# A change to a kernel

A Trainium2 kernel in raw Bass. Each change is traced through the code before it is run; then its result is given, and at the end why.

## The inputs

From the reference program:

~~~python
D_MODEL = 1024
BATCH = 1
SEQ = 1024
DEPTH = 1
DEC_BATCH = 8
DEC_SEQ = 8
PAST_LEN = 2048
PAGE_SIZE = 128
HEAD_DIM = 64
DSW_GROUPS = ((128, 1), (512, 4), (2048, 16))
DSW_HPG = 4
DSW_HEADS = DSW_HPG * len(DSW_GROUPS)
DSW_WIDTH = DSW_HEADS * HEAD_DIM
DSW_OUT = DSW_HPG * HEAD_DIM
SB_HEADS = 8
SB_WIDTH = SB_HEADS * HEAD_DIM
SB_BIAS_INIT = -6.0
MEM_LEN = 256
MEM_HEADS = 4
MEM_WIDTH = MEM_HEADS * HEAD_DIM
D_FF = 4 * D_MODEL
IN_WIDTH = 3 * DSW_WIDTH + 3 * SB_WIDTH + 2 * D_MODEL
REL_BUCKETS = 32
REL_MAX_DIST = 2048
Q_BLOCK = 128
EPS = 1e-6
NEG_INF = -1e30
POOL_NUM, POOL_DEN = 5, 4
kernel_name = 'hybrid_dilated_stickbreaking_decoder_step'
~~~

The reference program's inputs, by name, type and shape:

~~~text
x_prompt: float32 [1, 1024, 1024]
x_sample: float32 [8, 8, 1024]
mem_prompt: float32 [1, 256, 1024]
cache_win1_k: float32 [1, 8, 128, 4, 64]
cache_win1_v: float32 [1, 8, 128, 4, 64]
cache_win2_k: float32 [1, 8, 512, 4, 64]
cache_win2_v: float32 [1, 8, 512, 4, 64]
cache_win3_k: float32 [1, 8, 2048, 4, 64]
cache_win3_v: float32 [1, 8, 2048, 4, 64]
cache_sb_k: float32 [1, 160, 128, 8, 64]
cache_sb_v: float32 [1, 160, 128, 8, 64]
cache_mem_k: float32 [1, 8, 256, 4, 64]
cache_mem_v: float32 [1, 8, 256, 4, 64]
page_table: int32 [8, 16]
norm_mix: float32 [1, 1024]
w_in: float32 [1, 1024, 5888]
w_branch_a: float32 [1, 256, 1024]
w_branch_b: float32 [1, 512, 1024]
w_out: float32 [1, 1024, 1024]
rel_bias: float32 [32, 12]
sb_bias: float32 [1, 8]
norm_cross: float32 [1, 1024]
norm_mem: float32 [1, 1024]
w_cq: float32 [1, 1024, 256]
w_ck: float32 [1, 1024, 256]
w_cv: float32 [1, 1024, 256]
w_co: float32 [1, 256, 1024]
norm_mlp: float32 [1, 1024]
w_up: float32 [1, 1024, 4096]
w_down: float32 [1, 4096, 1024]
norm_final: float32 [1024]
~~~

## The kernel

This version passes the check below. Parts that the changes do not touch are left out, as marked.

~~~python
from contextlib import ExitStack
import numpy as np
import concourse.bass as bass
from concourse import mybir
F32 = mybir.dt.float32
F32R = mybir.dt.float32r
I32 = mybir.dt.int32
ALU = mybir.AluOpType
ACT = mybir.ActivationFunctionType
AX = mybir.AxisListType
P = 128
D = 1024
KT = D // P
SEQ = 1024
NB = 8
NQ = 8
TOK = SEQ + NB * NQ
TT = SEQ // P + 1
HD = 64
# ... lines 20 to 22 left out
SBH = 8
SBW = SBH * HD
MEM = 256
PAGES = 16
# ... lines 27 to 34 left out
def bucket_runs(dil):
# ... lines 36 to 41 left out
    for m in range(1, NTAPS + 1):
        if m == NTAPS or b[m] != b[start]:
            runs.append((start, m, int(b[start])))
# ... lines 45 to 48 left out
def hybrid_decoder_kernel(nc, ins, outs, scratch):
    (x_prompt, x_sample, mem_prompt, w1k, w1v, w2k, w2v, w3k, w3v, sbk, sbv, memk, memv, page_table,
# ... lines 51 to 59 left out
    REACH = [min(w // P + 1, SEQ // P) for w, _ in GROUPS]
# ... lines 61 to 65 left out
    def slot(key, parts):
        slot_of[key] = len(slots)
        slots.append(parts)
# ... lines 69 to 111 left out
    unit_no = {k: i for i, (k, _) in enumerate(units)}
    count = {"a": 0, "v": 0}
    emptied = []
    for _, e in units:
        count[e] += 1
        emptied.append((e, count[e]))
    NEWK = NB * NQ
    SAMPLE_KEYS = [P, 512, 1024]
    WINW = sum(SAMPLE_KEYS) + 3 * NEWK
    sm = [("sw", h) for h in range(2)]
    sm += [("pw", h, t) for h in range(HPG) for t in range(SEQ // P)]
    sm += [("sx", h) for h in range(2)]
    sm += [("px", h, t) for h in range(HPG) for t in range(SEQ // P)]
    sm_no = {k: i for i, k in enumerate(sm)}
    def blocks(u):
        k = sm[u]
# ... lines 128 to 133 left out
    def width(u):
        return sum(w for _, _, w in blocks(u))
    def quads(u):
        b = blocks(u)
        return [b[i:i + 4] for i in range(0, len(b), 4)]
    quad_base = [0]
    for u in range(len(sm)):
        quad_base.append(quad_base[-1] + len(quads(u)))
# ... lines 142 to 154 stand in the diff
    def lo_of(s):
        return max(0, s[3] * P - s[2] * 512)
    def span(s):
        return 512 - lo_of(s) if s[0] == "p" else 256 if s[2] >= 0 else NEWK
    def rows(s):
        return NEWK if s[0] == "s" and s[2] < 0 else P
    def diagonal(s):
        return s[0] == "p" and s[3] >= 4 * s[2]
    with ExitStack() as ctx:
        def sb(name, shape, dt=F32):
            return ctx.enter_context(nc.sbuf_tensor(name, shape, dt))
# ... lines 166 to 170 left out
        RX = sb("RX", [P, KT * TOK])
# ... lines 172 to 196 left out
        sbb = sb("sbb", [P, SBH])
        brow = sb("brow", [1, 4, 64])
        newmask = sb("newmask", [NEWK, NB, SBH, NQ])
        qbb = sb("qbb", [P, 4, NB, 16])
        mx = sb("mx", [P, len(sm), 3])
        nm = sb("nm", [P, len(sm)])
        Zs = sb("Zs", [P, len(sm)])
        rz = sb("rz", [P, len(sm)])
        pg = sb("pg", [1, NB * PAGES], I32)
        early = ExitStack()
        def sb_in(stack, name, shape, dt=F32):
            return stack.enter_context(nc.sbuf_tensor(name, shape, dt))
        RH = sb_in(early, "RH", [P, KT * TOK])
        RQ = sb_in(early, "RQ", [P, 19968])
# ... lines 211 to 223 left out
        qblk = cut(RO, 2 * TOK + 2048, 6, NB, 32)
# ... lines 225 to 230 left out
        TsN = cut(RO, 2 * TOK + 2048 + 6 * NB * 32, 2, 3, NEWK)
# ... lines 232 to 246 left out
        bsel = cut(RQ, LN + 4164, 2, NB)
# ... lines 248 to 251 left out
        KR, VR = 4, 8
        kpg = cut(RQ, 8 * TOK + TT * SBW, KR, SBW)
        vpg = cut(RQ, 8 * TOK + TT * SBW + KR * SBW, VR, SBW)
        zb = cut(RX, 0, 3, 512)
# ... lines 256 to 258 left out
        ab = cut(RX, 4224, 3, 512)
# ... lines 260 to 269 left out
        qcb = cut(RQ, 10752, 2, NB, 32)
# ... lines 271 to 340 left out
        s_kp = [sem(f"k_page_landed{i}") for i in range(KR)]
        s_vp = [sem(f"v_page_landed{i}") for i in range(VR)]
        s_bkt = sem("page_keys_turned")
# ... lines 344 to 346 left out
        s_bz = sem("sb_scores_clamped")
        s_bl = sem("sb_log_ready")
        s_bsp = sem("sb_softplus_ready")
        s_bR = sem("sb_running_sum_ready")
        s_bc = sem("sb_exponent_ready")
        s_ba = sem("sb_weights_ready")
        s_bam = sem("sb_weights_masked")
        s_bv = sem("sb_values_added")
# ... lines 355 to 423 left out
        def chunk_free(eng, n):
            kind, v = chunk_freed[n]
            eng.wait_ge(s_kt if kind == "k" else s_vu, v)
        outs_b = [i for i in range(NS) if i in last_of.values()]
        out_no = {i: n for n, i in enumerate(outs_b)}
        norm_order = [0, 3, 1, 2, 4]
        V_ROW_STORES = 2 * 5
        def p_of(u):
            kind = sm[u][0]
            return pS if kind == "sw" else pP[:, u % 3, :] if kind == "pw" else pX[:, u % 3, :]
        def sb_bank(i):
            return bank((0, 1, 2, 5)[i % 4])
        samples = [u for u, k in enumerate(sm) if k[0][0] == "s"]
        sample_no = {u: i for i, u in enumerate(samples)}
        def quad_evacuate(eng, copy, u, j):
# ... lines 439 to 444 left out
            n = quads(u)[j][0][2]
            runs = [(x, w) for x, (_, _, w) in enumerate(quads(u)[j])]
# ... lines 447 to 457 left out
        for i, s in enumerate(steps):
# ... lines 459 to 464 left out
        for i, s in enumerate(steps):
            c = chain_of(s)
            before_of.append(seen[c][0] if c in seen else None)
            place_of.append(seen[c][1] + 1 if c in seen else 0)
# ... lines 469 to 473 left out
        def out_before(i):
            s = steps[i]
# ... lines 476 to 482 left out
        def _(sp):
            def weights(key):
                i = slot_of[key]
                if i >= RING:
                    before = slot_keys[i - RING]
                    if before in split_no:
                        sp.wait_ge(s_wl, split_no[before] + 1)
                    else:
                        sp.wait_ge(s_lin, slot_end[before])
                at = 0
                for src, k, n in slots[i]:
                    dst = ring[:, i % RING, at:at + k * n].rearrange("p (k n) -> p k n", k=k)
                    sp.dma_start(dst, src).then_inc(s_w[i % RING], 16)
                    at += k * n
            def x_tile(i):
                if i >= 2:
                    sp.wait_ge(s_xt, i - 1)
# ... lines 500 to 505 left out
                sp.dma_start(xn[0:src.shape[0], i % 2, :], src).then_inc(s_x[i % 2], 16)
            sp.dma_start(pg[:, :], page_table.rearrange("(o b) p -> o (b p)", o=1)).then_inc(s_pg, 16)
# ... lines 508 to 514 left out
            sp.wait_ge(s_nv, turn_base[("va", 2)] + 5)
            sp.wait_ge(s_kout[0], 2 * 32)
            sp.wait_ge(s_kout[1], 32)
            for n, (_, hf, kv, b, part) in enumerate(wchunks):
                if n >= 3:
                    chunk_free(sp, n - 3)
                q = 4 * hf + b
                if part == 0:
                    sp.dma_start(kvw[:, n % 3, 0:GW],
                                 win_cache[kv][0, q].rearrange("k h d -> k (h d)")).then_inc(s_kv[n % 3], 16)
                    sp.dma_start(kvw[:, n % 3, GW:5 * GW],
                                 win_cache[2 + kv][0, q].rearrange("(p r) h d -> p (r h d)", r=4)).then_inc(s_kv[n % 3], 16)
                else:
                    r0 = 4 * (part - 1)
                    src = win_cache[4 + kv][0, q].rearrange("(p r) h d -> p r (h d)", r=16)[:, r0:r0 + 4, :]
                    sp.dma_start(kvw[:, n % 3, 0:4 * GW].rearrange("p (r f) -> p r f", r=4), src).then_inc(s_kv[n % 3], 32)
            sp.wait_ge(s_rep, 16 * 3 * HPG)
            sp.wait_ge(s_oe, 2)
            for h in range(HPG):
                if h >= 1:
                    sp.wait_ge(s_Sr, sm_no[("pw", h - 1, 7)] + 1)
                for g in range(3):
                    copy = line_copies[g * HPG + h]
                    src = bass.AP(tensor=copy.tensor, offset=copy.offset + P - 1,
                                  ap=[[max(LINE) - 1, P], [1, REACH[g] * P]])
                    sp.dma_start(Th[:, SEG[g]:SEG[g + 1]], src).then_inc(s_T, 16)
            for name in ("qb", "kb", "vb"):
                for s in range(2):
                    weights((name, s))
# ... lines 544 to 561 stand in the diff
                x_tile(TT + t)
            for s in range(4):
                for name in ("ga", "gb", "br"):
                    weights((name, s))
            for s in range(4):
                weights(("wo", s))
# ... lines 568 to 571 left out
            unit_emptied(sp, ("wo", KT - 1))
            for n in range(NWC, len(chunks)):
                _, hf, kv, b, _ = chunks[n]
                if n >= NWC + 2:
                    chunk_free(sp, n - 2)
                sp.dma_start(chunk_buf(n),
# ... lines 578 to 583 left out
        def _(gp):
            chain = [0]
            def link(ins):
                chain[0] += 1
                ins.then_inc(s_gp, 1)
                gp.wait_ge(s_gp, chain[0])
# ... lines 590 to 593 left out
            with nc.allow_non_contiguous_dma(reason="small transposed inputs"):
                gp.dma_start(relT, rel_bias.rearrange("b h -> h b")).then_inc(s_small, 16)
                for i, g in enumerate((norm_mix, norm_cross, norm_mlp, norm_mem)):
                    gp.dma_start(gains[:, i, :], g[0].rearrange("(k p) -> p k", p=P)).then_inc(s_small, 16)
                gp.dma_start(gains[:, 4, :], norm_final.rearrange("(k p) -> p k", p=P)).then_inc(s_small, 16)
                gp.dma_start(sbb[:, :], sb_bias[0:1, :].to_broadcast([P, SBH])).then_inc(s_small, 16)
            link(nc.gpsimd.memset(ones[:, :], 1.0))
            link(nc.gpsimd.memset(negones[:, :], -1.0))
            link(nc.gpsimd.memset(ident[:, :], 0.0))
            link(nc.gpsimd.affine_select(out=ident[:, :], in_=ident[:, :], compare_op=ALU.not_equal, fill=1.0, base=0,
                                         pattern=[[-1, P]], channel_multiplier=1))
            link(nc.gpsimd.affine_select(out=negtri[:, :], in_=negones[:, :], compare_op=ALU.is_ge, fill=0.0, base=0,
                                         pattern=[[-1, P]], channel_multiplier=1))
            link(nc.gpsimd.affine_select(out=below[:, :], in_=ones[:, :], compare_op=ALU.is_gt, fill=0.0, base=0,
                                         pattern=[[1, P]], channel_multiplier=-1))
            def keep_new(t, b0, nb):
                link(nc.gpsimd.affine_select(out=t, in_=t, compare_op=ALU.is_ge, fill=0.0, base=-NQ * b0,
# ... lines 611 to 613 left out
            link(nc.gpsimd.memset(newmask[:, :, :, :], 1.0))
            link(keep_new(newmask[:, :, :, :], 0, NB))
            link(nc.gpsimd.memset(ohw, 0.0))
            link(nc.gpsimd.affine_select(out=ohw, in_=ohw, compare_op=ALU.not_equal, fill=1.0, base=0,
                                         pattern=[[-8, 16], [-1, 8]], channel_multiplier=1))
            link(nc.gpsimd.memset(qblk, 0.0))
# ... lines 620 to 633 left out
            for i in range(4):
                for h in range(HPG):
                    a = tap_rows[h:h + 1, 0:1, :]
                    src = bass.AP(tensor=a.tensor, offset=a.offset, ap=[[0, NQ], [(HPG * 3 + 1) * NTAPS, 3], [1, NTAPS]])
                    p0 = 32 * i + NQ * h
                    gp.dma_start(rowt[p0:p0 + NQ, :, :], src).then_inc(s_trow, 16)
            def rows_out(key, src, put):
                name, s = key
                if name in ("ka", "va"):
                    kv = 0 if name == "ka" else 1
                    dst, w = p_win[2 * s + kv], s_win[2 * s + kv]
                    t0 = TT - 1 - dst.shape[2] // P
                    put(dst[0, 0].rearrange("(t p) h d -> p t (h d)", p=P), src[:, t0:TT - 1, :])
                    n = w.shape[2]
# ... lines 648 to 653 left out
            for key in turned:
                gp.wait_ge(s_nv, turn_base[key] + 5)
                if key[0][0] == "k":
                    i = k_slots.index(key)
# ... lines 658 to 662 left out
            for i, s in enumerate(steps):
                if not needs_mask(s):
                    continue
                gp.wait_ge(s_ba, i + 1)
                if s[0] == "p":
                    t = ab[:, i % 3, lo_of(s):lo_of(s) + P]
                    nc.gpsimd.affine_select(out=t, in_=t, compare_op=ALU.is_gt, fill=0.0, base=0, pattern=[[1, P]],
                                            channel_multiplier=-1).then_inc(s_bam, 1)
                else:
                    t = ab[0:NEWK, i % 3, 0:64].rearrange("p (b h q) -> p b h q", b=1, h=SBH)
                    keep_new(t, s[1], 1).then_inc(s_bam, 1)
            for i, dst in enumerate((p_memk, p_memv)):
# ... lines 675 to 684 left out
            gp.wait_ge(s_mv, 16 * NB * len(win_cache))
# ... lines 686 to 688 left out
        def _(pe):
# ... lines 690 to 777 left out
            def prompt_scores(u):
                kind, h, t = sm[u]
# ... lines 780 to 795 left out
            def sample_scores(u):
                kind, hf = sm[u]
# ... lines 798 to 845 left out
            def prompt_values(u, following=None):
                kind, h, t = sm[u]
# ... lines 848 to 869 left out
            def sample_values(u):
                kind, hf = sm[u]
# ... lines 872 to 879 left out
                pe.wait_ge(s_ktv, max(i for i, (n, _) in enumerate(turns) if chunks[n][0:2] == (kind, hf)) + 1)
# ... lines 881 to 899 left out
            def attend(kinds):
                mine = [u for u, k in enumerate(sm) if k[0] in kinds]
                for u in mine:
                    if sm[u][0][0] == "s":
                        sample_scores(u)
                        sample_values(u)
                        continue
                    if sm[u - 2][0] != sm[u][0]:
# ... lines 908 to 924 left out
            def sb_scores(i):
                s = steps[i]
                if i >= 4:
                    pe.wait_ge(s_ba, i - 3)
                out = sb_bank(i)
                if s[0] == "p":
                    _, h, c, b = s
                    hp, lo = HD * (h % 2), lo_of(s)
                    pe.matmul(out[:, lo:512], kbT[hp:hp + HD, h // 2, b * P:(b + 1) * P],
                              qbT[hp:hp + HD, h // 2, c * 512 + lo:(c + 1) * 512], start=True, stop=True).then_inc(s_bS, 1)
                    return
                _, b, g = s
                n = rows(s)
                w = span(s)
                pe.matmul(out[0:n, 0:w], ones[0:1, 0:n], brow[0:1, :, :].rearrange("o j n -> o (j n)")[:, 0:w],
                          start=True, stop=False, skip_group_check=True)
                if g < 0:
                    for pair in range(4):
                        last = pe.matmul(out[0:n, pair * 16:(pair + 1) * 16], kbT[:, pair, SEQ:TOK], qbb[:, pair, b, :],
                                         start=False, stop=(pair == 3), skip_group_check=True)
                    last.then_inc(s_bS, 1)
                    return
                def page_scores(x):
                    n = b * PAGES + 4 * g + x
                    pe.wait_ge(s_bktv, n + 1)
                    for pair in range(4):
                        at = (3 - x) * 64 + pair * 16
                        last = pe.matmul(out[:, at:at + 16], ktp[:, n % 2, pair * P:(pair + 1) * P], qbb[:, pair, b, :],
                                         start=False, stop=(x == 3), skip_group_check=True)
                    last.then_inc(s_bku if x < 3 else s_bS, 1)
                for x in range(4):
                    n = b * PAGES + 4 * g + x
                    pe.wait_ge(s_kp[n % KR], 16 * (n // KR + 1))
                    if n >= 2:
                        pe.wait_ge(s_bktv, n - 1)
                    for pair in range(4):
                        at = 512 * (6 + n % 2) + pair * P
                        last = pe.transpose(psum[:, at:at + P], kpg[:, n % KR, pair * P:(pair + 1) * P], ident[:, :])
                    last.then_inc(s_bkt, 1)
                    if x >= 1:
                        page_scores(x - 1)
                page_scores(3)
            def sb_exponent(i):
                s = steps[i]
                n = rows(s)
                lo = lo_of(s) if s[0] == "p" else 0
                hi = lo + span(s)
                out = sb_bank(i)[0:n, lo:hi]
                before = earlier(i)
                pe.wait_ge(s_bsp, i + 1)
                last = pe.matmul(out, negtri[0:n, 0:n], spb[0:n, i % 2, lo:hi], start=False, stop=before is None,
                                 skip_group_check=True)
                if before is not None:
                    if s[0] == "p":
                        pe.wait_ge(s_bR, before + 1)
                        r = Rp[:, place(i) % 2, lo:hi]
                    else:
                        pe.wait_ge(s_bR, i + 1)
                        r = Rs[:, s[2] % 2, 1:5, :].rearrange("p j n -> p (j n)")
                    last = pe.matmul(out, negones[:, :], r, start=False, stop=True, skip_group_check=True)
                last.then_inc(s_bc, 1)
            def sb_values(i):
                s = steps[i]
                pe.wait_ge(s_ba, i + 1)
                if needs_mask(s):
                    pe.wait_ge(s_bam, mask_no[i] + 1)
                first = earlier(i) is None
                if s[0] == "p":
                    _, h, c, b = s
                    hp, lo = HD * (h % 2), lo_of(s)
                    if first and out_before(i) is not None:
                        pe.wait_ge(s_bo, out_before(i) + 1)
                    o = bank(3)[hp:hp + HD, lo:512]
                    pe.matmul(o, vb[:, b, h * HD:(h + 1) * HD], ab[:, i % 3, lo:512], start=first, stop=(b == 0),
                              skip_group_check=True).then_inc(s_bv, 1)
                    return
                _, b, g = s
                if first and out_before(i) is not None:
                    pe.wait_ge(s_bo, out_before(i) + 1)
                for x in range(4 if g >= 0 else 1):
                    n = b * PAGES + 4 * g + x
                    if g >= 0:
                        pe.wait_ge(s_vp[n % VR], 16 * (n // VR + 1))
                    for pair in range(4):
                        at = 16 * pair
                        if g < 0:
                            v, a = vb[0:NEWK, TT - 1, pair * P:(pair + 1) * P], ab[0:NEWK, i % 3, at:at + 16]
                        else:
                            v = vpg[:, n % VR, pair * P:(pair + 1) * P]
                            a = ab[:, i % 3, (3 - x) * 64 + at:(3 - x) * 64 + at + 16]
                        last = pe.matmul(bank(4)[:, at:at + 16], v, a, start=(g < 0 and pair == 0), stop=(g == 3 and x == 3),
                                         skip_group_check=True)
                last.then_inc(s_bv, 1)
# ... lines 1018 to 1026 left out
            attend(("sw", "pw"))
            turn_outputs(sm_no[("pw", HPG - 1, 7)] + 1, 0)
            pe.wait_ge(s_Sr, sm_no[("pw", HPG - 1, 7)] + 1)
            pe.wait_ge(s_ote, SEQ // P)
            project((("qb", 2), ("kb", 2), ("vb", 2)))
            pe.wait_ge(s_qk, 2)
# ... lines 1033 to 1046 stand in the diff
                x_turn(TT + t)
            for s in range(4):
                wa = use_slot(("ga", s))
                wb = use_slot(("gb", s))
                wr = use_slot(("br", s))
                for c in range(2):
# ... lines 1053 to 1077 left out
            turn_outputs(len(sm), SEQ // P)
# ... lines 1079 to 1104 left out
        def _(act):
            chain = [0]
            def link(ins):
                chain[0] += 1
                ins.then_inc(s_aa, 1)
                act.wait_ge(s_aa, chain[0])
# ... lines 1111 to 1120 left out
            def norm(i, src, n=TOK):
                r = norm_order.index(i)
# ... lines 1123 to 1129 left out
            moves = [(i, b) for b in range(NB) for i in range(len(win_cache))]
            def move_windows(n):
                for i, b in moves[0:n]:
                    c = win_cache[i]
                    w = (c.shape[2] - NQ) * GW
# ... lines 1135 to 1165 left out
            def probabilities(u):
                act.wait_ge(s_nmax, u + 1)
                w = width(u)
                nc.scalar.activation(p_of(u)[:, 0:w], p_of(u)[:, 0:w], ACT.Exp, bias=nm[:, u:u + 1],
                                     accum_out=Zs[:, u:u + 1]).then_inc(s_p, 1)
            def quad_out(u, j):
                quad_evacuate(act, nc.scalar.copy, u, j)
            def attend(kinds):
                mine = [u for u, k in enumerate(sm) if k[0] in kinds]
                for u in mine:
                    if sm[u][0][0] == "s":
# ... lines 1177 to 1189 stand in the diff
            for t in range(TT):
                x_evacuate(t)
            act.wait_ge(s_xe, TT)
            norm(0, xT)
            project((("qa", 3),))
# ... lines 1195 to 1200 left out
            def page_keys(n):
                act.wait_ge(s_bkt, n + 1)
                if n >= 2:
                    m = n - 2
                    if m % 4 < 3:
                        act.wait_ge(s_bku, 3 * (m // 4) + m % 4 + 1)
                    else:
# ... lines 1208 to 1235 stand in the diff
                x_evacuate(TT + t)
            for i in range(KT):
                for j, (g, b) in enumerate((("ga", "ba"), ("gb", "bb"))):
                    ps = take((g, i))
                    if i:
# ... lines 1241 to 1298 left out
        def _(dve):
            chain = [0]
            def link(ins):
                chain[0] += 1
                ins.then_inc(s_dv, 1)
                dve.wait_ge(s_dv, chain[0])
# ... lines 1305 to 1308 left out
            def norm(i, gain, src, dst, n=TOK):
                r = norm_order.index(i)
# ... lines 1311 to 1317 left out
                if dst is None:
# ... lines 1319 to 1337 left out
            def rows_in(key):
                name, s = key
                if name[0] == "k":
                    i = k_slots.index(key)
# ... lines 1342 to 1344 left out
                elif name[0] == "v":
# ... lines 1346 to 1355 left out
            def block_queries(src, dst, groups):
                for j in range(2 * groups):
                    for e in range(2):
                        c = (2 * (j % 2) + e) * NQ
                        last = nc.vector.tensor_copy(
                            dst[HD * e:HD * (e + 1), j, :, c:c + NQ],
                            src[HD * e:HD * (e + 1), j, SEQ:TOK].rearrange("p (b q) -> p b q", b=NB))
                last.then_inc(s_qk, 1)
            def scores(u):
                kind = sm[u][0]
                if kind[0] == "p":
# ... lines 1367 to 1372 left out
                if kind == "sw":
                    hf = sm[u][1]
                    parts = [(0, OLDK, Ts), (OLDK, WINW, TsN[:, hf, :, :].rearrange("p g n -> p (g n)"))]
                elif kind == "pw":
                    h = sm[u][1]
                    dve.wait_ge(s_T, 48 * (h + 1))
                    parts, at = [], 0
                    for g in range(3):
                        n = min(REACH[g], sm[u][2] + 1) * P
                        parts.append((at, at + n, Th[:, SEG[g + 1] - n:SEG[g + 1]]))
# ... lines 1383 to 1385 left out
                for x, (a, b, t) in enumerate(parts):
# ... lines 1387 to 1390 left out
                link(nc.vector.tensor_reduce(nm[:, u:u + 1], mx[:, u, 0:len(parts)], AX.X, ALU.max))
                nc.vector.tensor_scalar(nm[:, u:u + 1], nm[:, u:u + 1], -1.0, None, ALU.mult).then_inc(s_nmax, 1)
            def quad_out(u, j):
                quad_evacuate(dve, nc.vector.tensor_copy, u, j)
            def reciprocal(u):
                dve.wait_ge(s_p, u + 1)
                link(nc.vector.reciprocal(rz[:, u:u + 1], Zs[:, u:u + 1]))
            def sample_unit(u):
# ... lines 1399 to 1403 left out
                for j in range(len(quads(u))):
                    quad_out(u, j)
                dve.wait_ge(s_o, u + 1)
                hf = sm[u][1]
                o = psum[:, 512 * (6 + u % 2):512 * (6 + u % 2) + P].rearrange("p (b j n) -> p j b n", b=4, j=2)
                for e in range(2):
                    for j in range(2):
                        last = nc.vector.tensor_copy(
# ... lines 1412 to 1420 stand in the diff
                at = 512 * (6 + u % 2)
                nc.vector.tensor_scalar(onat[:, t, h * HD:(h + 1) * HD], psum[:, at:at + HD], rz[:, u:u + 1], None,
                                        ALU.mult).then_inc(s_oe, 1)
            def attend(kinds, n0):
                mine = [u for u, k in enumerate(sm) if k[0] in kinds]
                for u in mine:
# ... lines 1427 to 1435 stand in the diff
                    dve.wait_ge(s_ot, n0 + t + 1)
                    at = 512 * (4 + t % 2)
                    nc.vector.tensor_copy(oaT[:, :, t * P:(t + 1) * P],
                                          psum[:, at:at + 2 * P].rearrange("p (c n) -> p c n", c=2)).then_inc(s_ote, 1)
            dve.wait_ge(s_small, 16 * 7)
            link(nc.vector.memset(lines, NEG))
            for g, (_, d) in enumerate(GROUPS):
# ... lines 1443 to 1445 left out
            link(last)
            for g, (_, d) in enumerate(GROUPS):
# ... lines 1448 to 1452 left out
            for j in range(4):
                last = nc.vector.tensor_copy(brow[:, j, :].rearrange("o (h q) -> o h q", h=SBH),
                                             sbb[0:1, :].rearrange("o (h u) -> o h u", u=1).to_broadcast([1, SBH, NQ]))
            dve.wait_ge(s_cst, 1)
            link(nc.vector.tensor_reduce(oh, ohw.rearrange("p i r -> p r i"), AX.X, ALU.add))
            link(nc.vector.tensor_scalar(selr, oh, -1.0, -NEG, ALU.add, ALU.mult))
            link(nc.vector.memset(bsel, NEG))
# ... lines 1460 to 1463 left out
            link(nc.vector.memset(RP2, NEG))
# ... lines 1465 to 1467 left out
            link(nc.vector.tensor_copy(RP2[:, NQ:NQ + 4 * (NTAPS - 1) + 1:4], rowt[:, 1, :]))
            for t, rp, n in ((T1, RP1, P + NQ), (T2, RP2, 512 + NQ)):
                link(nc.vector.tensor_scalar(t, rp[:, NQ:NQ + n], oh[:, 0:1], None, ALU.mult))
                for q in range(1, NQ):
                    link(nc.vector.scalar_tensor_tensor(out=t, in0=rp[:, NQ - q:NQ - q + n], scalar=oh[:, q:q + 1], in1=t,
# ... lines 1473 to 1480 left out
            link(nc.vector.tensor_scalar(nw3, selr, rowt[:, 2, NTAPS - 1:NTAPS], None, ALU.add))
            for hf in range(2):
                for g, row in enumerate((T1[:, P:P + NQ], T2[:, 512:512 + NQ], nw3)):
                    last = nc.vector.tensor_tensor(
                        TsN[:, hf, g, :].rearrange("p (b j) -> p b j", b=NB),
                        row.rearrange("p (u j) -> p u j", u=1).to_broadcast([P, NB, NQ]),
                        bsel[:, hf, :].rearrange("p (b u) -> p b u", u=1).to_broadcast([P, NB, NQ]), ALU.add)
# ... lines 1488 to 1498 left out
            for e in range(2):
                for j in range(4):
                    last = nc.vector.tensor_copy(qbb[HD * e:HD * (e + 1), j, :, NQ * e:NQ * (e + 1)],
                                                 qbT[HD * e:HD * (e + 1), j, SEQ:TOK].rearrange("p (b q) -> p b q", b=NB))
# ... lines 1503 to 1510 left out
            def softplus(i):
                s = steps[i]
                n, w = rows(s), span(s)
                lo = lo_of(s) if s[0] == "p" else 0
                bias = sbb[:, s[1]:s[1] + 1] if s[0] == "p" else 0.0
                dve.wait_ge(s_bl, i + 1)
                if i >= 2:
                    dve.wait_ge(s_bc, i - 1)
                sp = spb[0:n, i % 2, lo:lo + w]
                ins = nc.vector.scalar_tensor_tensor(out=sp, in0=sb_bank(i)[0:n, lo:lo + w], scalar=bias,
                                                     in1=zb[0:n, i % 3, lo:lo + w], op0=ALU.add, op1=ALU.max)
                if needs_mask(s):
                    link(ins)
                    m, v = (below[:, :], sp[:, 0:P]) if s[0] == "p" else (newmask[:, s[1], :, :].rearrange("p h q -> p (h q)"), sp)
                    ins = nc.vector.tensor_tensor(v, v, m, ALU.mult)
                ins.then_inc(s_bsp, 1)
            def running(i):
                s = steps[i]
                w = span(s)
                before = earlier(i)
                dve.wait_ge(s_bsp, i + 1)
                if s[0] == "p":
                    lo, k = lo_of(s), place(i)
                    if before is None:
                        prev = max([x for x in range(i) if steps[x][0] == "p"], default=None)
                        if prev is not None:
                            dve.wait_ge(s_bc, prev + 1)
                        link(nc.vector.memset(Rp[:, :, :], 0.0))
                    else:
                        dve.wait_ge(s_bc, before + 1)
                        dve.wait_ge(s_bR, before + 1)
                    nc.vector.tensor_tensor(Rp[:, (k + 1) % 2, lo:512], Rp[:, k % 2, lo:512], spb[:, i % 2, lo:512],
                                            ALU.add).then_inc(s_bR, 1)
                    return
                g = s[2]
                if g < 0:
                    if i >= 1 and s[1] > 0:
                        dve.wait_ge(s_bc, last_of[("s", s[1] - 1)] + 1)
                    link(nc.vector.memset(Rs[:, 0, 4, :], 0.0))
                    nc.vector.tensor_copy(Rs[0:NEWK, 0, 4, :], spb[0:NEWK, i % 2, 0:64]).then_inc(s_bR, 1)
                    return
                dve.wait_ge(s_bc, before + 1)
                dve.wait_ge(s_bR, before + 1)
                for x in range(3, -1, -1):
                    dst = Rs[:, g % 2, x, :] if x else Rs[:, (g + 1) % 2, 4, :]
                    ins = nc.vector.tensor_tensor(dst, Rs[:, g % 2, x + 1, :], spb[:, i % 2, 64 * x:64 * (x + 1)], ALU.add)
                    if x:
                        link(ins)
                ins.then_inc(s_bR, 1)
            def output(i):
                if i not in out_no:
                    return
                s = steps[i]
                dve.wait_ge(s_bv, i + 1)
                if s[0] == "p":
                    _, h, c, _ = s
                    hp = HD * (h % 2)
                    nc.vector.tensor_copy(obT[hp:hp + HD, h // 2, c * 512:(c + 1) * 512],
                                          bank(3)[hp:hp + HD, :]).then_inc(s_bo, 1)
                    return
                o = bank(4)[:, 0:64].rearrange("p (j n) -> p j n", j=4)
                for e in range(2):
                    last = nc.vector.tensor_copy(obT[HD * e:HD * (e + 1), :, SEQ + NQ * s[1]:SEQ + NQ * (s[1] + 1)],
                                                 o[HD * e:HD * (e + 1), :, NQ * e:NQ * (e + 1)])
                last.then_inc(s_bo, 1)
            def clamp(i):
                s = steps[i]
                n, w = rows(s), span(s)
                lo = lo_of(s) if s[0] == "p" else 0
                bias = sbb[:, s[1]:s[1] + 1] if s[0] == "p" else 0.0
                dve.wait_ge(s_bS, i + 1)
# ... lines 1582 to 1595 stand in the diff
                for p, fold in ps:
                    last = nc.vector.tensor_tensor(fold(mgT[:, i, :]), p, fold(sg[:, 0, :]), ALU.mult)
                last.then_inc(s_ev, 1)
                ps = take(("bb", i))
                unit_emptied(dve, ("gb", i))
# ... lines 1601 to 1609 left out
            link(nc.vector.memset(qcb, 0.0))
# ... lines 1611 to 1646 left out
_OUTS = [(1, SEQ, D), (NB, NQ, D)]
_OUTS += [(1, 1, min(w, SEQ), HPG, HD) for w, _ in GROUPS for _ in range(2)]
_OUTS += [(1, 1, SEQ, SBH, HD)] * 2 + [(1, 1, MEM, HPG, HD)] * 2
_OUTS += [(1, NB, w, HPG, HD) for w, _ in GROUPS for _ in range(2)]
_OUTS += [(1, NB, NQ, SBH, HD)] * 2
def kernel(**inputs):
# ... lines 1653 to 1657 left out
    for name in _INS:
        a = np.ascontiguousarray(inputs[name])
        arrays[f"in_{name}"] = a
        ins.append(nc.dram_tensor(f"in_{name}", a.shape, _mybir.dt.from_np(a.dtype), kind="ExternalInput").ap())
    for i, shape in enumerate(_OUTS):
        outs.append(nc.dram_tensor(f"out_{i}", shape, F32, kind="ExternalOutput").ap())
    scratch = (nc.dram_tensor("bias_lines", (12, 1152), F32).ap(), nc.dram_tensor("tap_rows", (12, 3, NTAPS), F32).ap(),
               nc.dram_tensor("line_copies", (12, P, 1152), F32).ap())
# ... lines 1666 to 1668 left out
~~~

## The check

Each version is built for the chip and then run in the instruction-level simulator with its race detector on. The run must end, and the outputs must be finite and agree with the reference within bounds. A version can fail by a data race, a semaphore race, a deadlock, NaN or inf, wrong values, a read of memory that it has not written, or a refusal by the build. The simulator fills memory that was never written with NaN and refuses most reads of bytes that still belong to an earlier tile. The race detector takes semaphore waits and drains, with what follows from them, as order. Queue order serves between TensorE's matmuls and transposes, except in the row-tile case below; on another engine it does not order a compute instruction's write after an earlier compute instruction's read, whatever the distance. It also counts as data races, when nothing orders them, two engines on one PSUM bank and 32-partition quadrant, reads included; two matmuls from different row tiles of one tiling mode into one bank and quadrant; and two Pool instructions in which different Q7 cores both read or both write the same 16 partitions, the cores being counted from each operand's start partition. A wait on an engine's compute instruction covers its earlier compute instructions. Most reads of SBUF or PSUM bytes last written under another tensor's name are refused, padding included.

## Change 1, to the kernel above

~~~diff
--- before.py
+++ after.py
@@ -142,13 +142,10 @@
     psteps = [("p", h, c, b) for h in range(SBH) for c in range(2) for b in range(4 * c + 3, -1, -1)]
     ssteps = [("s", b, g) for b in range(NB) for g in range(-1, 4)]
     steps = []
-    j = 0
-    for i, s in enumerate(psteps):
-        steps.append(s)
-        while j < len(ssteps) and (j + 1) * len(psteps) <= (i + 1) * len(ssteps):
-            steps.append(ssteps[j])
-            j += 1
+    for x in range(NB):
+        steps += [s for s in psteps if s[1] == x] + [s for s in ssteps if s[1] == x]
     NS = len(steps)
+    AHEAD = 3
     last_of = {}
     for i, s in enumerate(steps):
         last_of[("p", s[1], s[2]) if s[0] == "p" else ("s", s[1])] = i
@@ -544,18 +541,25 @@
             sp.wait_ge(s_pg, 16)
             sp.wait_ge(s_ote, SEQ // P)
             sp.wait_ge(s_out, 16 * 6)
-            for n in range(NB * PAGES):
+            def page_of(n):
                 i = (n // PAGES) * PAGES + PAGES - 1 - n % PAGES
-                page = sp.value_load(pg[0:1, i:i + 1], min_val=0, max_val=sbk.shape[1] - 1)
-                if n >= KR:
-                    sp.wait_ge(s_bkt, n - KR + 1)
-                sp.dma_start(kpg[:, n % KR, :],
-                             sbk[0, bass.ds(page, 1)].rearrange("o t h d -> (o t) (h d)")).then_inc(s_kp[n % KR], 16)
-                if n >= VR:
-                    m = n - VR
-                    sp.wait_ge(s_bv, steps.index(("s", m // PAGES, (m % PAGES) // 4)) + 1)
-                sp.dma_start(vpg[:, n % VR, :],
-                             sbv[0, bass.ds(page, 1)].rearrange("o t h d -> (o t) (h d)")).then_inc(s_vp[n % VR], 16)
+                return sp.value_load(pg[0:1, i:i + 1], min_val=0, max_val=sbk.shape[1] - 1)
+            def step_of(n):
+                return steps.index(("s", n // PAGES, (n % PAGES) // 4))
+            loads = [((step_of(n - KR) - AHEAD if n >= KR else -AHEAD, 0, n), "k", n) for n in range(NB * PAGES)]
+            loads += [((step_of(n - VR) + 1 if n >= VR else -AHEAD, 1, n), "v", n) for n in range(NB * PAGES)]
+            for _, kind, n in sorted(loads):
+                page = page_of(n)
+                if kind == "k":
+                    if n >= KR:
+                        sp.wait_ge(s_bkt, n - KR + 1)
+                    sp.dma_start(kpg[:, n % KR, :],
+                                 sbk[0, bass.ds(page, 1)].rearrange("o t h d -> (o t) (h d)")).then_inc(s_kp[n % KR], 16)
+                else:
+                    if n >= VR:
+                        sp.wait_ge(s_bv, step_of(n - VR) + 1)
+                    sp.dma_start(vpg[:, n % VR, :],
+                                 sbv[0, bass.ds(page, 1)].rearrange("o t h d -> (o t) (h d)")).then_inc(s_vp[n % VR], 16)
             sp.wait_ge(s_bv, NS)
             sp.wait_ge(s_out, 16 * V_ROW_STORES)
             for t in range(TT):
@@ -1033,14 +1037,15 @@
             unit_emptied(pe, ("vb", 2))
             unit_emptied(pe, ("vb", 3))
             pe.wait_ge(s_nv, turn_base[("vb", 1)] + 5)
-            sb_scores(0)
-            for i in range(NS + 2):
-                if 1 <= i <= NS:
-                    sb_exponent(i - 1)
-                if i + 1 < NS:
-                    sb_scores(i + 1)
-                if i >= 2:
-                    sb_values(i - 2)
+            for i in range(AHEAD):
+                sb_scores(i)
+            for i in range(NS + 1):
+                if i < NS:
+                    sb_exponent(i)
+                if i + AHEAD < NS:
+                    sb_scores(i + AHEAD)
+                if i >= 1:
+                    sb_values(i - 1)
             pe.wait_ge(s_bo, len(outs_b))
             pe.wait_ge(s_ba, NS)
             for t in range(TT):
@@ -1177,13 +1182,15 @@
                         for i, (n, _) in enumerate(turns):
                             if chunks[n][0:2] == sm[u]:
                                 turned_keys(i)
-                    probabilities(u)
                     if sm[u][0][0] == "s":
+                        probabilities(u)
                         for j in range(len(quads(u))):
                             quad_out(u, j)
-                    elif sm[u - 2][0] == sm[u][0]:
+                        continue
+                    if sm[u - 2][0] == sm[u][0]:
                         for j in range(len(quads(u - 2))):
                             quad_out(u - 2, j)
+                    probabilities(u)
                 for u in mine[-2:]:
                     for j in range(len(quads(u))):
                         quad_out(u, j)
@@ -1208,28 +1215,37 @@
                         act.wait_ge(s_bS, steps.index(("s", m // PAGES, (m % PAGES) // 4)) + 1)
                 at = 512 * (6 + n % 2)
                 nc.scalar.copy(ktp[:, n % 2, :], psum[:, at:at + 512]).then_inc(s_bktv, 1)
-            for i in range(NS + 1):
-                if i < NS:
-                    s = steps[i]
-                    n, w = rows(s), span(s)
-                    lo = lo_of(s) if s[0] == "p" else 0
-                    if s[0] == "s" and s[2] >= 0:
-                        for x in range(4):
-                            page_keys(s[1] * PAGES + 4 * s[2] + x)
-                    z = zb[0:n, i % 3, lo:lo + w]
-                    act.wait_ge(s_bz, i + 1)
-                    link(nc.scalar.activation(z, z, ACT.Exp))
-                    nc.scalar.activation(z, z, ACT.Ln, bias=1.0).then_inc(s_bl, 1)
-                if i >= 1:
-                    s = steps[i - 1]
-                    n, w = rows(s), span(s)
-                    lo = lo_of(s) if s[0] == "p" else 0
-                    act.wait_ge(s_bc, i)
-                    if i - 1 >= 3:
-                        act.wait_ge(s_bv, i - 3)
-                    bias = sbb[:, s[1]:s[1] + 1] if s[0] == "p" else 0.0
-                    nc.scalar.activation(ab[0:n, (i - 1) % 3, lo:lo + w], sb_bank(i - 1)[0:n, lo:lo + w], ACT.Exp,
-                                         bias=bias).then_inc(s_ba, 1)
+            def step_keys(i):
+                s = steps[i]
+                if s[0] == "s" and s[2] >= 0:
+                    for x in range(4):
+                        page_keys(s[1] * PAGES + 4 * s[2] + x)
+            def logarithm(i):
+                s = steps[i]
+                n, w = rows(s), span(s)
+                lo = lo_of(s) if s[0] == "p" else 0
+                z = zb[0:n, i % 3, lo:lo + w]
+                act.wait_ge(s_bz, i + 1)
+                link(nc.scalar.activation(z, z, ACT.Exp))
+                nc.scalar.activation(z, z, ACT.Ln, bias=1.0).then_inc(s_bl, 1)
+            def weigh(i):
+                s = steps[i]
+                n, w = rows(s), span(s)
+                lo = lo_of(s) if s[0] == "p" else 0
+                act.wait_ge(s_bc, i + 1)
+                if i >= 3:
+                    act.wait_ge(s_bv, i - 2)
+                bias = sbb[:, s[1]:s[1] + 1] if s[0] == "p" else 0.0
+                nc.scalar.activation(ab[0:n, i % 3, lo:lo + w], sb_bank(i)[0:n, lo:lo + w], ACT.Exp, bias=bias).then_inc(s_ba, 1)
+            for i in range(AHEAD):
+                step_keys(i)
+            logarithm(0)
+            for i in range(NS):
+                if i + 1 < NS:
+                    logarithm(i + 1)
+                weigh(i)
+                if i + AHEAD < NS:
+                    step_keys(i + AHEAD)
             act.wait_ge(s_bv, NS)
             act.wait_ge(s_bR, NS)
             for t in range(TT):
@@ -1412,9 +1428,9 @@
                             oaT[HD * e:HD * (e + 1), j, SEQ + 32 * hf:SEQ + 32 * (hf + 1)].rearrange("p (b q) -> p b q", b=4),
                             o[HD * e:HD * (e + 1), j, :, NQ * e:NQ * (e + 1)])
                 last.then_inc(s_oe, 1)
-            def prompt_output(u):
+            def prompt_output(u, j0=0):
                 _, h, t = sm[u]
-                for j in range(len(quads(u))):
+                for j in range(j0, len(quads(u))):
                     quad_out(u, j)
                 reciprocal(u)
                 dve.wait_ge(s_o, u + 1)
@@ -1427,9 +1443,13 @@
                     if sm[u][0][0] == "s":
                         sample_unit(u)
                         continue
+                    behind = u - 2 if sm[u - 2][0] == sm[u][0] else None
+                    if behind is not None:
+                        for j in range(min(2, len(quads(behind)))):
+                            quad_out(behind, j)
                     scores(u)
-                    if sm[u - 2][0] == sm[u][0]:
-                        prompt_output(u - 2)
+                    if behind is not None:
+                        prompt_output(behind, 2)
                 prompt_output(mine[-2])
                 prompt_output(mine[-1])
                 for t in range(SEQ // P):
@@ -1582,14 +1602,15 @@
                 nc.vector.tensor_scalar(zb[0:n, i % 3, lo:lo + w], sb_bank(i)[0:n, lo:lo + w], bias, BIG, ALU.add,
                                         ALU.min).then_inc(s_bz, 1)
             clamp(0)
-            for i in range(NS + 3):
-                if 1 <= i <= NS:
-                    softplus(i - 1)
-                    running(i - 1)
-                if i + 1 < NS:
-                    clamp(i + 1)
-                if i >= 3:
-                    output(i - 3)
+            clamp(1)
+            for i in range(NS + 2):
+                if i < NS:
+                    softplus(i)
+                    running(i)
+                if i + 2 < NS:
+                    clamp(i + 2)
+                if i >= 2:
+                    output(i - 2)
             for i in range(KT):
                 ps = take(("ba", i))
                 unit_emptied(dve, ("ga", i))
~~~

### Trace

1. The diff, hunk by hunk.
- Step list: `steps` becomes, for each x, 12 prompt steps then 5 sample steps; `AHEAD = 3`.
- SP: K and V page loads are sorted by a key (`kpg`, `vpg`, `s_kp`, `s_vp`, `s_bkt`, `s_bv`), and `value_load` runs once per load.
- PE: scores run three steps ahead, values one step behind (banks 0, 1, 2, 5; 6, 7; 3, 4).
- ACT attention: quads of u-2 come before `probabilities(u)`.
- ACT stick-breaking: split into `step_keys`, `logarithm`, `weigh` (`zb`, `ab`, `ktp`).
- DVE attention: two quads of u-2 move before `scores(u)`; `j0` is added.
- DVE stick-breaking: `clamp` two ahead, `output` two behind (`zb`, `spb`, `Rp`, `Rs`).

2. Step list. Each x gives 4 + 8 prompt steps and 5 sample steps, so 17, and NS = 136. Batch 0 has g=-1 at 12 and g=0..3 at 13..16; the last step is 135. Inside a chain the order is unchanged (b descending, g ascending). `before_of`, `place_of`, `last_of` and `outs_b` are derived from `steps`, so they follow the new list.

3. Score banks. Can `sb_scores(i + AHEAD)` hit a bank still in use? Step i+3 uses the bank of step i-1. `pe.wait_ge(s_ba, i - 3)` with i+3 in place of i asks `s_ba >= i`, which is `weigh(i-1)`. That waited on `s_bc`, the exponent on `s_bsp`, and softplus on `s_bl`, so clamp, softplus, exponent and weigh of that step are all over. At i=0, scores(3) takes bank 5 with no wait; at i=1, scores(4) takes bank 0 and needs `s_ba >= 1`. Two engines never hold one bank.

4. Prologue. Scores(0..2) now go to banks 0, 1, 2 before any exponent; earlier scores(2) came after `sb_exponent(0)`. Are the projection's readers out of bank 2? PE waits on `("vb", 2)`, `("vb", 3)` and `s_nv` at `turn_base[("vb", 1)] + 5` first. These are the last two projection units and the last turned key. The unit-to-bank map is left out; waits on the final units cover the evacuators' earlier instructions where both engines are named. The printed lines show no uncovered reader.

5. ACT and PE as a cycle. For sample step 13: PE issues scores(13) at i=10, after exponent(10). It needs `s_ba >= 10`, `weigh(9)`. ACT reaches `step_keys(13)` at i=10 after logarithm(11) and weigh(10). logarithm(11) needs clamp(11), hence scores(11), issued at PE i=8. weigh(10) needs exponent(10), already before scores(13), and `s_bv >= 8`, values(7), issued at i=8. So ACT arrives. Inside, page 0 and page 1 transpose into banks 6 and 7, page 2 waits `s_bktv >= 1`; ACT's copy of page 2 waits `s_bku >= 1`, raised by `page_scores(0)`, issued before page 2's transposes. Page 5 (m=3) waits `s_bS` for step 13, issued before step 14. No cycle.

6. DVE in the same ring. At DVE i: softplus(i) needs logarithm(i) (ACT loop i-1) and exponent(i-2). clamp(i+2) needs scores(i+2), PE iteration i-1, and through its page keys ACT loop i-1, whose weigh(i-1) needs softplus(i-1), already past. output(i-2) needs values(i-2), PE iteration i-1. Next chain: the c=0 chain of head 0 ends at step 3; values(4) at PE i=5 may wait for output(3), at DVE i=5, which sits behind softplus(5) and clamp(7). Scores(7) was at PE i=4 and exponent(5) precedes values(4). It closes. `out_before`'s body is left out.

7. `zb` reuse. clamp(i+2) writes slot (i-1)%3. ACT's logarithm(i-1) ended before softplus(i-1). Does DVE's own read by softplus(i-1) precede the write under a wait, since queue order does not serve? `running(i)` waits `s_bsp >= i+1`, covering softplus(i) and earlier DVE instructions, and comes just before clamp(i+2). Ordered.

8. `spb`, `Rp`, `Rs`. softplus(i) overwrites `spb[i%2]`: PE's exponent(i-2) is met by `s_bc >= i-1`; DVE's running(i-2) is covered by running(i-1)'s wait `s_bsp >= i`. `Rp`: running(i) writes the slot exponent(before) read, after `s_bc >= before+1`. At a chain start (step 4, b=7) the memset waits on `prev = 3`, `s_bc >= 4`; DVE's running(3) is covered because step 4 is diagonal and `running(4)` waits on `s_bsp >= 5`. `Rs`: g=-1 of batch 1 waits on exponent(16); g=0 writes `Rs[0, 1..3]` and `Rs[1, 4]`, and each later g waits on the previous exponent. Sample exponent(i) waits `s_bR >= i+1`, and running(i) waits only on exponent(before), so adjacent sample steps do not cross-wait.

9. `ab`. weigh(i) writes slot i%3 after `s_bv >= i-2`, values(i-3), which itself waited for Pool's `s_bam` when masked. weigh(0..2) need none. Values(i-1) waits `s_ba >= i`. Loop ends: PE i=136 runs values(135); DVE i=137 runs output(135).

10. SP order. K load n has key step_of(n-4)-3, the PE iteration issuing the transposes it waits for; V load n has key step_of(n-8)+1, the iteration of values it waits for. First loads: K 0..3 and V 0..7 at -3; K 4 at 13-3=10, V 8 at 14. At equal keys K is first, as PE issues scores before values. Can an earlier SP wait hold back a load PE needs? A needed load's release event precedes its consumer in PE order, and everything queued before it has a smaller or equal key, so no. `s_kp` slot counts still rise one load at a time, because load n+4 waits for page n's transposes, which waited for load n. The second `value_load` reads the same index with the same bounds after `s_pg`.

11. Attention reorder. ACT's quads of u-2 need PE's transposes, which need `s_p` of u-2, given two units earlier. DVE calls `quad_out` for quads 0 and 1, then scores, then calls it for the rest through `j0=2`: every quad once, in ascending order. A unit with one or two quads leaves an empty range. Final units use `j0=0`, and they were never `behind` in this kind. Does PE issue scores(u) in a way needing the old order? Lines of `prompt_values` and its `following` are left out; printed lines show no wait of u-2's transposes on scores(u) or `probabilities(u)`.

12. Weighing. Ring depths match the new distances: four banks for three ahead, three `zb` slots for clamp two ahead. The riskiest new access is clamp(i+2) rewriting `zb[(i-1)%3]`, closed by `dve.wait_ge(s_bsp, i + 1)` in `running`. The remaining doubt is the hidden attention code on PE. The forecast is a pass.

Verdict before the run: it passes the check (chance of passing: 82 in 100).

### Result

The version passed the check.

## Why change 1 passed

A near version deadlocked:

~~~text
DeadlockException: Deadlock detected!
simulate(): machine quiescent with 34 timeline(s) still parked — deadlock:
  core 0 I-16516: parked on SemWait { wait: SyncWait { sync_type: semaphore, id: 175, ant_name: Some("sb_exponent_ready"), wait_mode: sem_ge_imm, wait_value: Some(12), wait_reg: None }, receive_overhead_ns: 4 }
  core 0 I-19501: parked on SemWait { wait: SyncWait { sync_type: semaphore, id: 170, ant_name: Some("sb_scores_ready"), wait_mode: sem_ge_imm, wait_value: Some(14), wait_reg: None }, receive_overhead_ns: 7 }
[cut]
~~~

From that version to this one:

~~~diff
--- before.py
+++ after.py
@@ -146,4 +146,5 @@
         steps += [s for s in psteps if s[1] == x] + [s for s in ssteps if s[1] == x]
     NS = len(steps)
+    AHEAD = 3
     last_of = {}
     for i, s in enumerate(steps):
@@ -541,16 +542,23 @@
             sp.wait_ge(s_ote, SEQ // P)
             sp.wait_ge(s_out, 16 * 6)
-            for n in range(NB * PAGES):
+            def page_of(n):
                 i = (n // PAGES) * PAGES + PAGES - 1 - n % PAGES
-                page = sp.value_load(pg[0:1, i:i + 1], min_val=0, max_val=sbk.shape[1] - 1)
-                if n >= KR:
-                    sp.wait_ge(s_bkt, n - KR + 1)
-                sp.dma_start(kpg[:, n % KR, :],
-                             sbk[0, bass.ds(page, 1)].rearrange("o t h d -> (o t) (h d)")).then_inc(s_kp[n % KR], 16)
-                if n >= VR:
-                    m = n - VR
-                    sp.wait_ge(s_bv, steps.index(("s", m // PAGES, (m % PAGES) // 4)) + 1)
-                sp.dma_start(vpg[:, n % VR, :],
-                             sbv[0, bass.ds(page, 1)].rearrange("o t h d -> (o t) (h d)")).then_inc(s_vp[n % VR], 16)
+                return sp.value_load(pg[0:1, i:i + 1], min_val=0, max_val=sbk.shape[1] - 1)
+            def step_of(n):
+                return steps.index(("s", n // PAGES, (n % PAGES) // 4))
+            loads = [((step_of(n - KR) - AHEAD if n >= KR else -AHEAD, 0, n), "k", n) for n in range(NB * PAGES)]
+            loads += [((step_of(n - VR) + 1 if n >= VR else -AHEAD, 1, n), "v", n) for n in range(NB * PAGES)]
+            for _, kind, n in sorted(loads):
+                page = page_of(n)
+                if kind == "k":
+                    if n >= KR:
+                        sp.wait_ge(s_bkt, n - KR + 1)
+                    sp.dma_start(kpg[:, n % KR, :],
+                                 sbk[0, bass.ds(page, 1)].rearrange("o t h d -> (o t) (h d)")).then_inc(s_kp[n % KR], 16)
+                else:
+                    if n >= VR:
+                        sp.wait_ge(s_bv, step_of(n - VR) + 1)
+                    sp.dma_start(vpg[:, n % VR, :],
+                                 sbv[0, bass.ds(page, 1)].rearrange("o t h d -> (o t) (h d)")).then_inc(s_vp[n % VR], 16)
             sp.wait_ge(s_bv, NS)
             sp.wait_ge(s_out, 16 * V_ROW_STORES)
@@ -1030,11 +1038,11 @@
             unit_emptied(pe, ("vb", 3))
             pe.wait_ge(s_nv, turn_base[("vb", 1)] + 5)
-            for i in range(3):
+            for i in range(AHEAD):
                 sb_scores(i)
             for i in range(NS + 1):
                 if i < NS:
                     sb_exponent(i)
-                if i + 3 < NS:
-                    sb_scores(i + 3)
+                if i + AHEAD < NS:
+                    sb_scores(i + AHEAD)
                 if i >= 1:
                     sb_values(i - 1)
@@ -1208,26 +1216,35 @@
                 at = 512 * (6 + n % 2)
                 nc.scalar.copy(ktp[:, n % 2, :], psum[:, at:at + 512]).then_inc(s_bktv, 1)
-            for i in range(NS + 1):
-                if i < NS:
-                    s = steps[i]
-                    n, w = rows(s), span(s)
-                    lo = lo_of(s) if s[0] == "p" else 0
-                    if s[0] == "s" and s[2] >= 0:
-                        for x in range(4):
-                            page_keys(s[1] * PAGES + 4 * s[2] + x)
-                    z = zb[0:n, i % 3, lo:lo + w]
-                    act.wait_ge(s_bz, i + 1)
-                    link(nc.scalar.activation(z, z, ACT.Exp))
-                    nc.scalar.activation(z, z, ACT.Ln, bias=1.0).then_inc(s_bl, 1)
-                if i >= 1:
-                    s = steps[i - 1]
-                    n, w = rows(s), span(s)
-                    lo = lo_of(s) if s[0] == "p" else 0
-                    act.wait_ge(s_bc, i)
-                    if i - 1 >= 3:
-                        act.wait_ge(s_bv, i - 3)
-                    bias = sbb[:, s[1]:s[1] + 1] if s[0] == "p" else 0.0
-                    nc.scalar.activation(ab[0:n, (i - 1) % 3, lo:lo + w], sb_bank(i - 1)[0:n, lo:lo + w], ACT.Exp,
-                                         bias=bias).then_inc(s_ba, 1)
+            def step_keys(i):
+                s = steps[i]
+                if s[0] == "s" and s[2] >= 0:
+                    for x in range(4):
+                        page_keys(s[1] * PAGES + 4 * s[2] + x)
+            def logarithm(i):
+                s = steps[i]
+                n, w = rows(s), span(s)
+                lo = lo_of(s) if s[0] == "p" else 0
+                z = zb[0:n, i % 3, lo:lo + w]
+                act.wait_ge(s_bz, i + 1)
+                link(nc.scalar.activation(z, z, ACT.Exp))
+                nc.scalar.activation(z, z, ACT.Ln, bias=1.0).then_inc(s_bl, 1)
+            def weigh(i):
+                s = steps[i]
+                n, w = rows(s), span(s)
+                lo = lo_of(s) if s[0] == "p" else 0
+                act.wait_ge(s_bc, i + 1)
+                if i >= 3:
+                    act.wait_ge(s_bv, i - 2)
+                bias = sbb[:, s[1]:s[1] + 1] if s[0] == "p" else 0.0
+                nc.scalar.activation(ab[0:n, i % 3, lo:lo + w], sb_bank(i)[0:n, lo:lo + w], ACT.Exp, bias=bias).then_inc(s_ba, 1)
+            for i in range(AHEAD):
+                step_keys(i)
+            logarithm(0)
+            for i in range(NS):
+                if i + 1 < NS:
+                    logarithm(i + 1)
+                weigh(i)
+                if i + AHEAD < NS:
+                    step_keys(i + AHEAD)
             act.wait_ge(s_bv, NS)
             act.wait_ge(s_bR, NS)
~~~

The likeliest break was a ring between PE and ACT at the first page step, 13. PE issues scores(13) in its trip i=10, before exponent(11), and inside it `page_scores(0)` needs `s_bktv >= 1`, which ACT's `page_keys` raises.

In the near version ACT copied those keys in its loop trip 13, after trip 12 had waited `act.wait_ge(s_bc, i)` with i=12. That value needs exponent(11), which PE issues only after scores(13). The first printed line, `sb_exponent_ready` at 12, is likely that ACT wait. The second, `sb_scores_ready` at 14, is likely DVE's clamp(13).

Now `step_keys(i + AHEAD)` puts step 13's copies in ACT trip 10, right after weigh(10), which needs `s_bc >= 11`, exponent(10), and `s_bv >= 8`, values(7). PE issues both before scores(13), so the ring is open. The deciding rule comes from the code and the message: engines run their streams in order, so a wait must not sit ahead of what its producer needs.

The old SP loop held a second ring, not run. K page 9, needed by scores(15) in PE trip 12, stood behind V page 8's wait `s_bv >= 14`, values(13), in PE trip 14. The sorted keys place K page 8 at 11, K page 9 also at 11, and V page 8 at 14.

On a chip. No chip run of this version is shown, and a pass in the simulator leaves that open.

The trace in hindsight. Step 5 decided it: it placed scores(13) in PE trip 10 and `step_keys(13)` after weigh(10) in ACT trip 10, and showed what weigh(10) needs. Step 10 closed the SP ring in the same way.

No step's conclusion is false here. Step 8 is loose in two reasons: the wait on `s_bsp` covers running(3) whether or not step 4 is diagonal, and a sample running(i) also waits on `s_bsp` and `s_bR`, not only on exponent(before). Step 12 called the `zb` rewrite the riskiest access, while the near version broke at the key copies that step 5 had already closed.

Steps 4 and 11 rested on left-out lines: the bank map of the projection units, `prompt_values` and `quad_evacuate`. The simulated run settles those doubts, and the unprinted body behind `out_before` in step 6, for the checker.

To carry over. When one engine's work is moved several loop trips ahead, recount for every engine that feeds it, the DMA queue included, whether its in-order stream reaches the needed instruction before a wait on something the moved work now precedes.
